# A change to a kernel

A Trainium2 kernel in raw Bass. Each change is traced through the code before it is run; then its result is given, and at the end why.

## The inputs

From the reference program:

~~~python
D_MODEL = 1024
BATCH = 1
SEQ = 1024
DEPTH = 1
CHUNK = 64
GDN_HEADS = 4
GDN_DK = 128
GDN_DV = 128
GDN_QK = GDN_HEADS * GDN_DK
GDN_VW = GDN_HEADS * GDN_DV
CONV_K = 4
FX_HEADS = 8
FX_DH = 64
FX_W = FX_HEADS * FX_DH
Q_BLOCK = 128
PEER_HEADS = 8
PEER_NKEYS = 128
PEER_DKEY = 256
PEER_TOPK = 16
PEER_NEXPERTS = PEER_NKEYS * PEER_NKEYS
PEER_TOKEN_BLOCK = 128
DEEPNORM_ALPHA = (2.0 * DEPTH) ** 0.25
DEEPNORM_BETA = (8.0 * DEPTH) ** -0.25
IN_SIZES = (GDN_QK, GDN_QK, GDN_VW, GDN_VW, GDN_HEADS, GDN_HEADS, FX_W, FX_W, FX_W, FX_HEADS, D_MODEL, D_MODEL)
IN_WIDTH = sum(IN_SIZES)
IN_VALUE_SEGMENTS = (2, 8)
kernel_name = 'hybrid_gdn_fox_peer_deepnorm'
_drawn_inputs = setup_inputs
def setup_inputs(seed: int = 0) -> dict:
    key = jax.random.key(seed)
    ks = jax.random.split(key, 20)
    f32 = jnp.float32
    L = DEPTH
    beta = DEEPNORM_BETA
    col_scale = np.ones((IN_WIDTH,), np.float32)
    off = np.cumsum((0,) + IN_SIZES)
    for seg in IN_VALUE_SEGMENTS:
        col_scale[off[seg]:off[seg + 1]] = beta
    nrm = jax.random.normal
    x = nrm(ks[0], (BATCH, SEQ, D_MODEL), f32)
    w_in = nrm(ks[1], (L, D_MODEL, IN_WIDTH), f32) * (D_MODEL ** -0.5) * jnp.asarray(col_scale)
    gdn_conv_w = nrm(ks[2], (L, CONV_K, 2 * GDN_QK + GDN_VW), f32) * (CONV_K ** -0.5)
    gdn_a_log = jnp.log(jax.random.uniform(ks[3], (L, GDN_HEADS), f32, 1.0, 16.0))
    dt = jnp.exp(jax.random.uniform(ks[4], (L, GDN_HEADS), f32, math.log(1e-3), math.log(1e-1)))
    gdn_dt_bias = dt + jnp.log(-jnp.expm1(-dt))
    gdn_norm_w = 1.0 + 0.02 * nrm(ks[5], (L, GDN_DV), f32)
    fox_f_bias = 2.0 + 0.1 * nrm(ks[6], (L, FX_HEADS), f32)
    w_out_gdn = nrm(ks[7], (L, GDN_VW, D_MODEL), f32) * (GDN_VW ** -0.5) * beta
    w_out_fox = nrm(ks[8], (L, FX_W, D_MODEL), f32) * (FX_W ** -0.5) * beta
    w_o = nrm(ks[9], (L, D_MODEL, D_MODEL), f32) * (D_MODEL ** -0.5) * beta
    ln1_g = 1.0 + 0.02 * nrm(ks[10], (L, D_MODEL), f32)
    ln1_b = 0.02 * nrm(ks[11], (L, D_MODEL), f32)
    peer_wq = nrm(ks[12], (L, D_MODEL, PEER_HEADS * PEER_DKEY), f32) * (D_MODEL ** -0.5)
    peer_keys = nrm(ks[13], (L, PEER_HEADS, 2, PEER_NKEYS, PEER_DKEY // 2), f32) * ((PEER_DKEY // 2) ** -0.5)
    peer_u = nrm(ks[14], (L, PEER_NEXPERTS, D_MODEL), f32) * (D_MODEL ** -0.5)
    peer_v = nrm(ks[15], (L, PEER_NEXPERTS, D_MODEL), f32) * beta
    ln2_g = 1.0 + 0.02 * nrm(ks[16], (L, D_MODEL), f32)
    ln2_b = 0.02 * nrm(ks[17], (L, D_MODEL), f32)
    return {'x': x, 'w_in': w_in, 'gdn_conv_w': gdn_conv_w, 'gdn_a_log': gdn_a_log, 'gdn_dt_bias': gdn_dt_bias, 'gdn_norm_w': gdn_norm_w, 'fox_f_bias': fox_f_bias, 'w_out_gdn': w_out_gdn, 'w_out_fox': w_out_fox, 'w_o': w_o, 'ln1_g': ln1_g, 'ln1_b': ln1_b, 'peer_wq': peer_wq, 'peer_keys': peer_keys, 'peer_u': peer_u, 'peer_v': peer_v, 'ln2_g': ln2_g, 'ln2_b': ln2_b}
def setup_inputs(seed=0):
    import zlib
    import numpy as np
    out = dict(_drawn_inputs(seed))
    spreads = {}
    factors = {'gdn_norm_w': 4.391, 'fox_f_bias': 35.928, 'ln2_g': 8.16, 'ln2_b': 8.214}
    for name, (base, spread) in spreads.items():
        noise = np.random.default_rng([zlib.crc32(name.encode()), seed]).standard_normal(out[name].shape)
        drawn = base * np.exp(spread * noise) if base else spread * noise
        out[name] = __import__('jax').numpy.asarray(drawn.astype(out[name].dtype))
    for name, factor in factors.items():
        out[name] = (out[name] * factor).astype(out[name].dtype)
    return out
~~~

## The kernel

This version passes the check below. Parts that the changes do not touch are left out, as marked.

~~~python
import concourse.bass as bass
from concourse import mybir
from contextlib import ExitStack
F32 = mybir.dt.float32
U32 = mybir.dt.uint32
ALU = mybir.AluOpType
ACT = mybir.ActivationFunctionType
AX = mybir.AxisListType
D = 1024
SEQ = 1024
P = 128
KB = D // P
T = 256
NB = SEQ // T
TT = T // P
NT = SEQ // P
# ... lines 17 to 19 left out
PH = 8
TOPK = 16
SEL = PH * TOPK
ALPHA = 2.0 ** 0.25
NEG = -3.0e38
ROWS = 96
BETA0, FOX0 = 32, 64
LEVELS = 6
# ... lines 28 to 38 stand in the diff
DELTA = [u for c in range(TT) for u in
         ([] if c else [("nrm", 0)]) + [("prod", c)] + [v for l in range(LEVELS) for v in [("lev", LEVELS * c + l)] + ([("og", c - 1)] if c and l == 1 else [])]
         + [("wu", c), ("ws", c), ("o", c)]] + [("og", TT - 1)]
# ... lines 42 to 46 left out
def order():
# ... lines 48 to 51 left out
    units = [(kind, 0, i) for kind, i in early]
    done = 0
    for n, (kind, i) in enumerate(DELTA[1:]):
# ... lines 55 to 57 left out
        if (kind, i) in gates:
            m = 2 * gates.index((kind, i))
            half = (len(here) + 1) // 2
# ... lines 61 to 63 left out
    for b in range(NB):
# ... lines 65 to 74 left out
        after = PROJECT if b + 1 < NB else []
        done = 0
        choose = CHOOSE if b else PASSES[0]
        for n, (kind, i) in enumerate(choose):
            units.append((kind, b, i))
            upto = min(len(after), max(0, (n - 1) * len(after) // (len(choose) - 4)))
# ... lines 81 to 91 stand in the diff
    return SHARE[kind] * (1.0 + 0.7 * b if kind in ("att", "ato") else 1.0)
def phase_step(toks, n, f):
# ... lines 94 to 101 stand in the diff
    dots, toks = [0], [0]
    ready, run, lately = 0, 0.0, 0
    for n, (kind, b, i) in enumerate(UNITS):
        if kind == "sel":
            ready, lately = T * b + TOPK * i, 0
        if kind == "idx":
            ready = T * (b + 1) if b else P * (i + 1)
        lately += 1
        if n <= first:
            want = max(0, ready - TOPK) + round(TOPK * lately / 7) if ready else 0
        else:
            run += share(kind, b) if n < alone else 0.0
# ... lines 114 to 132 stand in the diff
            ready = VSECOND + (P - LAG - VSECOND) * max(0, dots[s] - SECOND) // (T - SECOND)
# ... lines 134 to 152 stand in the diff
    place, upos, vpos = 0, [], []
    for s in range(1, len(dots)):
        du, dv = dots[s] - dots[s - 1], toks[s] - toks[s - 1]
        assert du + dv <= NR
        for i in range(max(du, dv)):
            if i < du:
                upos.append(place)
                place += 1
# ... lines 161 to 186 stand in the diff
    if name == "pq":
        return 0, n % 3, 9 * P
    if name in ("mix", "wo"):
# ... lines 190 to 195 left out
def item_loads():
    count, value = {}, {}
    for b in range(NB):
        merge = [("mix", i) for i in range(8)] if b else [("gt", i) for i in range(8)] + [("mo", i) for i in range(8)]
        for name, n in PITEMS + merge + [("wo", 0), ("wo", 1)] + [("pq", n) for n in range(16)]:
# ... lines 201 to 208 stand in the diff
    return range(TT) if b else range(i // PH, i // PH + 1)
# ... lines 210 to 216 stand in the diff
            return ctx.enter_context(nc.sbuf_tensor(name, shape, dt))
        def sem(name):
            return ctx.enter_context(nc.semaphore(name))
        def sems(name, n=2):
            return [sem(f"{name}{i}") for i in range(n)]
        def dram(name, *shape):
            return nc.dram_tensor(name, list(shape), F32, kind="Internal").ap()
        banks = ctx.enter_context(nc.psum_tensor("banks", [P, 8 * 512], F32))
        B = [banks[:, 512 * i:512 * (i + 1)] for i in range(8)]
# ... lines 226 to 229 left out
        d_h1 = dram("d_h1", SEQ, D)
        ident = sb("ident", [P, P])
# ... lines 232 to 244 left out
        ln2B = sb("ln2B", [P, 2, D])
        iota16 = sb("iota16", [P, TOPK])
        wslot = sb("wslot", [P, 2, 4096])
        eidx = sb("eidx", [P, 2 * TT, PH, TOPK], U32)
        idxT = sb("idxT", [P, 2 * TT, P], U32)
        gate = sb("gate", [P, 2 * TT, PH, TOPK])
        ring = sb("ring", [P, NR, D])
        h_cur = sb("h_cur", [P, 3, D])
        dots = sb("dots", [P, 2, SEL])
        wgt = sb("wgt", [P, SEL])
        wide32 = sb("wide32", [P, 32 * 8 * PHASE + 20])
        pst, pmv = sb("pst", [P, 2, 6]), sb("pmv", [P, 2])
        arena = sb("arena", [P, ARENA])
        class Region:
            def __init__(self, at):
                self.at = at
            def take(self, *shape, rows=P):
                n = 1
                for s in shape:
                    n *= s
                v = arena[0:rows, self.at:self.at + n]
                self.at += n
                assert self.at <= ARENA, self.at
                if len(shape) == 2:
                    v = v.rearrange("p (a b) -> p a b", a=shape[0])
                if len(shape) == 3:
                    v = v.rearrange("p (a b c) -> p a b c", a=shape[0], b=shape[1])
                return v
# ... lines 273 to 282 left out
        sm = [r.take(T, rows=ROWS) for _ in range(6)]
# ... lines 284 to 290 left out
        after_rows = r.at
        h1T = r.take(KB, T)
        qp = r.take(2, T)
        sc = r.take(2, TT, P)
        tv, ti, tf = (r.take(2, TT, TOPK) for _ in range(3))
        cand = r.take(TT, NCAND)
        eq = Region(0).take(2 * TT * TOPK, TOPK)
        bv, bi = (r.take(TT, TOPK) for _ in range(2))
        gsum, top1 = r.take(TT, PH), r.take(TT)
        pos, fab = (r.take(2, TT, TOPK) for _ in range(2))
        eidf = r.take(TT, SEL)
        st, mv = r.take(2, 6), r.take(2)
# ... lines 303 to 316 left out
        eidf1 = part(864, 1, SEL)
        kept = ln2B[:, :, :].rearrange("p k (i j c) -> p (k i) j c", j=2, c=P)
        PICK = [(tv0, ti0, tf0, cand0, bv0, bi0, gsum0, pos0, fab0, top10, eq0)] + [
# ... lines 320 to 325 stand in the diff
        sq = Region(r.at).take(8, T)
        MT, QK = r.take(GH, P), r.take(GH, P)
        X, Tm = r.take(GH, P), r.take(GH, P)
        Pm = r.take(GH, P)
        MS = r.take(2, GH, P)
        kbg, u, wT = kbT, Tm, Pm
# ... lines 332 to 379 left out
        s_w = [sems(f"s_w{i}_", 4) for i in range(2)]
# ... lines 381 to 383 left out
        s_smE, s_smU, s_smL, s_smX = (sem(n) for n in ("s_smE", "s_smU", "s_smL", "s_smX"))
        s_rows, s_rowst, s_rT, s_rTe, s_gb = (sem(n) for n in ("s_rows", "s_rowst", "s_rT", "s_rTe", "s_gb"))
        g = {k: sem("g_" + k) for k in (
# ... lines 387 to 389 left out
        s_fev, s_fkst, s_fvst = sems("s_fev"), sems("s_fkst"), sem("s_fvst")
        s_att, s_qa = sems("s_att"), sem("s_qa")
        s_S, s_sc, s_ex = sems("s_S"), sems("s_sc"), sems("s_ex")
        s_T, s_Te, s_O, s_Oe, s_On = sem("s_T"), sem("s_Te"), sem("s_O"), sem("s_Oe"), sem("s_On")
        s_OT, s_OTe = sem("s_OT"), sem("s_OTe")
        s_ga, s_gb2, s_sga, s_sg, s_yb, s_mix = (sems(n) for n in ("s_ga", "s_gb2", "s_sga", "s_sg", "s_yb", "s_mix"))
        s_var, s_std, s_h1, s_h1st = sem("s_var"), sem("s_std"), sem("s_h1"), sem("s_h1st")
        s_hT, s_hTe = sem("s_hT"), sem("s_hTe")
# ... lines 398 to 414 stand in the diff
        PB = 25
        MIXED = {"sm": 1, "conv": 2, "z": 14, "fqk": 16, "fv": 24}
        def projected(b, kind, i):
            return PB * b + MIXED[kind] + i
        @block.sync
        def _(sp):
# ... lines 421 to 425 left out
            def fetch(name, n):
                half, q, size = home(name, n)
# ... lines 428 to 436 left out
            def sm_(b, i):
                sp.wait_ge(s_proj, projected(b, "sm", 0))
                next_items(b, 0, 1)
            def conv(b, c):
# ... lines 441 to 533 left out
            def wo(b, i):
# ... lines 535 to 543 left out
            def ln_(b, tt):
                if tt == TT - 1:
                    sp.wait_ge(s_h1, TT * (b + 1))
                    sp.dma_start(d_h1[b * T:(b + 1) * T, :].rearrange("(t p) d -> p t d", p=P), h1).then_inc(s_h1st, 16)
            def scored(b, i):
                sp.wait_ge(s_scr, PH * b + i + 1)
# ... lines 550 to 552 left out
            def top(b, n):
                if n == 0:
                    scored(b, 0)
# ... lines 556 to 561 stand in the diff
            for dst, src in ((cw[:, :, :], conv_w), (bias_c[:, :], bias96), (alog_c[:, :], alog96),
                             (normB[:, :], norm_w.to_broadcast([P, P]))):
                sp.dma_start(dst, src).then_inc(s_cst, 16)
# ... lines 565 to 571 stand in the diff
            for n in range(3):
                sp.wait_ge(s_out[n], 16 * len(range(n, NT, 3)))
        @block.gpsimd
        def _(pool):
# ... lines 576 to 592 left out
            for l in range(LEVELS + 1):
# ... lines 594 to 602 left out
                pool.drain()
                pool.affine_select(out=w, in_=w, compare_op=ALU.is_gt, fill=0.0, base=s,
                                   pattern=[[2 * s, nb], [0, s]], channel_multiplier=-1)
# ... lines 606 to 614 stand in the diff
                    pool.wait_ge(s_vq, V_AT[BEFORE[p]] // 4 + 1)
            def gather_u(k):
                n, c = divmod(k, SEL)
                if c % TOPK == 0:
                    pool.wait_ge(s_sel, chosen(n // TT, PH * n * (n < TT) + c // TOPK))
                place_free(UPOS[k])
                if k >= NU:
                    pool.wait_ge(s_dot, k - NU + 1)
# ... lines 623 to 627 left out
            def gather_v(k):
# ... lines 629 to 633 left out
                if k % 4 == 0 and k // 4 >= NQ:
                    pool.wait_ge(s_vq, k // 4 - NQ + 1)
                pool.indirect_dma_start(
                    out=place(VPOS[k]), out_offset=None, in_=ev,
# ... lines 638 to 643 stand in the diff
                        gather_u(us[i])
                    if i < len(vs):
                        gather_v(vs[i])
        @block.scalar
        def _(act):
            act.wait_ge(s_cst, 16 * 4)
            act.activation(alog_c[:, :], alog_c[:, :], ACT.Exp).then_inc(s_cst2, 1)
            def spread(n, f):
                at = 128 * PHASE * (f % 2)
                act.activation(wide32[:, at:at + 128 * PHASE].rearrange("p (j i r) -> p j i r", j=4, i=PHASE)[:, :, :, 27],
# ... lines 654 to 676 stand in the diff
                        act.activation(wgt[:, :], dots[:, n % 2, :], ACT.Gelu).then_inc(s_gel, 1)
                    for f in range(2, 32 // PHASE):
                        if s == phase_step(TOKS, n, f):
                            act.wait_ge(s_vq, 32 * n + PHASE * (f - 1))
                            spread(n, f)
                    if s == SUMMED[n] + 1:
                        act.wait_ge(s_yv, n + 1)
                        act.activation(pmv[:, 1:2], pmv[:, 1:2], ACT.Sqrt).then_inc(s_ys, 1)
                    if s == SUMMED[n] + 2:
                        act.wait_ge(s_y, n + 1)
                        act.dma_start(out[n * P:(n + 1) * P, :], h_cur[:, n % 3, :]).then_inc(s_out[n % 3], 16)
            def sv(b, i):
# ... lines 689 to 693 left out
            def conv(b, c):
# ... lines 695 to 883 left out
            def top(b, n):
# ... lines 885 to 890 left out
            def sel(b, i):
                bv, gsum, top1 = PICK[b][4], PICK[b][6], PICK[b][9]
                e0 = (TT * b + tiles(b, i)[0]) % (2 * TT)
                act.wait_ge(s_gx, chosen(b, i))
                if b >= 2 and i == 0:
                    act.wait_ge(s_wm, TT * (b - 1))
# ... lines 897 to 902 left out
            def cand_(b, i):
                if i + 1 < PH:
                    scores(PH * b + i + 1)
            def idx(b, i):
                if b == 0:
# ... lines 908 to 927 stand in the diff
            dve.wait_ge(s_cst, 16 * 4)
            dve.wait_ge(s_cst2, 1)
            dve.tensor_scalar(alog_c[:, :], alog_c[:, :], -1.0, None, ALU.mult)
# ... lines 931 to 947 left out
            def moments(v, stats, mean_var):
                for k in range(2):
                    dve.bn_stats(stats[:, k, :], v[:, k * 512:(k + 1) * 512])
                dve.drain()
                dve.bn_aggr(mean_var[:, 0:2], flat(stats[:, :, :]))
                dve.drain()
                return dve.tensor_scalar(mean_var[:, 1:2], mean_var[:, 1:2], 1e-5, None, ALU.add)
            def normed(v, gb, mean_var):
                dve.reciprocal(mean_var[:, 1:2], mean_var[:, 1:2])
                dve.drain()
                dve.tensor_scalar(v, v, mean_var[:, 0:1], mean_var[:, 1:2], ALU.subtract, ALU.mult)
                dve.drain()
                dve.tensor_tensor(v, v, gb[:, 0, :], ALU.mult)
# ... lines 961 to 967 stand in the diff
                        dve.wait_ge(s_ln2, 32)
                        normed(y, ln2B, pmv).then_inc(s_y, 1)
                    if s == SUMMED[n] + 1:
                        dve.wait_ge(s_vq, (P // 4) * (n + 1))
                        for k in range(2):
                            last = dve.scalar_tensor_tensor(y[:, k * 512:(k + 1) * 512], y[:, k * 512:(k + 1) * 512],
                                                            ALPHA, BY[k][:, :], ALU.mult, ALU.add)
                        last.then_inc(s_yev, 1)
                        dve.drain()
                        moments(y, pst, pmv).then_inc(s_yv, 1)
                    if s == DOTTED[n] + 1:
                        dve.wait_ge(s_gel, n + 1)
                        dve.tensor_tensor(wgt[:, :], wgt[:, :], gate[:, n % (2 * TT), :, :].rearrange("p h k -> p (h k)"),
                                          ALU.mult).then_inc(s_wm, 1)
                for k in range(DOTS[s - 1], DOTS[s]):
                    n, c = divmod(k, SEL)
                    if c == 0:
                        dve.wait_ge(s_h[n % 3], 16 * (n // 3 + 1))
                        dve.wait_ge(s_gel, max(0, n - 1))
                        if n >= 2:
# ... lines 988 to 997 stand in the diff
                dve.wait_ge(s_rowst, 16 * b)
                V, A, E, U, L, XS = sm
                dve.tensor_scalar(V, B[4][0:ROWS, 0:T], bias_c[:, :], None, ALU.add)
                dve.memset(onesr, 1.0)
                dve.drain()
                dve.scalar_tensor_tensor(A, V, -1.0, V, ALU.mult, ALU.max).then_inc(s_smE, 1)
                dve.wait_ge(s_smX, b + 1)
                dve.tensor_scalar(U, E, 1.0, None, ALU.add).then_inc(s_smU, 1)
# ... lines 1006 to 1125 left out
                dve.tensor_tensor(flat(vn), flat(u), B[3][:, :], ALU.subtract).then_inc(g["vn"], 1)
# ... lines 1127 to 1140 left out
                dve.tensor_tensor(flat(o), flat(o), zs[:, c, :], ALU.mult).then_inc(g["og"], 1)
# ... lines 1142 to 1176 left out
            def wo(b, i):
# ... lines 1178 to 1182 left out
                dve.scalar_tensor_tensor(part, part, ALPHA, B[4 + tt][:, :], ALU.mult, ALU.add).then_inc(s_natev[tt], 1)
            def ln_(b, tt):
                dve.drain()
                moments(h1[:, tt, :], st, mv).then_inc(s_var, 1)
                dve.wait_ge(s_std, TT * b + tt + 1)
                normed(h1[:, tt, :], ln1B, mv).then_inc(s_h1, 1)
            def top(b, n):
                i, j = divmod(n, 2)
                tv, ti = PICK[b][0:2]
                if j == 0:
                    dve.wait_ge(s_sce, PH * b + min(i, PH - 1) + 1)
                dve.drain()
                last = top16([(sc[:, j, tt, :] if i < PH else kept[:, i - PH, j, :], tv[:, j, k, :], ti[:, j, k, :])
# ... lines 1196 to 1202 stand in the diff
                dve.wait_ge(s_gxe, chosen(b, i))
# ... lines 1204 to 1211 stand in the diff
                nt = len(tiles(b, i))
                dve.drain()
                tail = TOPK // 2
# ... lines 1215 to 1227 left out
            def sel(b, i):
                tv, ti, tf, cand, bv, bi, _, pos, fab, _, eq = PICK[b]
                nt = len(tiles(b, i))
                e0 = (TT * b + tiles(b, i)[0]) % (2 * TT)
                eidf_ = eidf if b else EIDF[i // PH]
                c = i % PH
                fa, fb, far = fab[:, 0, :, :], fab[:, 1, :, :], pos[:, 0, :, :]
# ... lines 1235 to 1244 left out
                dve.drain()
                hot = eq.rearrange("p (l a) i -> p l a i", a=TOPK)
                dve.tensor_tensor(hot, hot, tf.rearrange("p k t i -> p (k t) i")[:, :, None, :].to_broadcast([P, 2 * nt, TOPK, TOPK]), ALU.mult)
# ... lines 1248 to 1269 stand in the diff
                        pe.transpose(BY[0][:, 0:P], wgt[:, :], ident[:, :]).then_inc(s_wT, 1)
                for q in range(TOKS[s - 1] // 4, TOKS[s] // 4):
                    n, m = divmod(q, 32)
                    if m % PHASE == 0:
                        pe.wait_ge(s_w32, 32 // PHASE * n + m // PHASE + 1)
                    pe.wait_ge(s_quad[q % NQ], 64 * (q // NQ + 1))
                    for k in range(2):
                        for j in range(4):
                            at = 32 * (4 * PHASE * (m // PHASE % 2) + PHASE * j + m % PHASE) + 27 - m
                            last = pe.matmul(BY[k][32 * j:32 * j + 32, :], wide32[:, at:at + 32],
                                             place(VPOS[4 * q + j])[:, k * 512:(k + 1) * 512],
                                             start=(m == 0), stop=(m == 31))
                    last.then_inc(s_vq, 1)
            def arrived(b, name, n):
                half, q, size = home(name, n)
                pe.wait_ge(s_w[half][q], 16 * LOADS[b, name, n])
            def block_mm(bank, w, rhs, nk=KB, k0=0):
                for k in range(nk):
                    last = pe.matmul(bank, w[:, k0 + k, :], rhs[:, k, :], start=(k == 0), stop=(k == nk - 1))
                return last
# ... lines 1290 to 1544 left out
            def scores(b, i):
                pe.wait_ge(s_pqe, PH * b + i + 1)
                pe.wait_ge(s_sce, PH * b + i)
                for j in range(2):
                    w = item("pq", 2 * i + j, 9)
                    for tt in range(TT):
                        at = (j * TT + tt) * P
# ... lines 1552 to 1554 left out
            def top(b, n):
                if n == 0:
                    pe.wait_ge(s_hTe, TT * (b + 1))
# ... lines 1558 to 1561 left out
            def cand_(b, i):
                if i + 1 < PH:
                    scores(b, i + 1)
            def idx(b, i):
                if b == 0:
                    pe.wait_ge(s_sel, PH * (i + 1))
                    if i:
# ... lines 1569 to 1587 stand in the diff
    import concourse.bacc as bacc
    from concourse.bass_utils import run_bass_kernel_spmd
    def blocks(w, width):
# ... lines 1591 to 1603 left out
    arrays = {
# ... lines 1605 to 1617 left out
        "bias96": bias,
        "alog96": alog,
        "norm_w": np.asarray(gdn_norm_w)[0:1],
# ... lines 1621 to 1626 stand in the diff
           for k, v in arrays.items()}
    out = nc.dram_tensor("out", (SEQ, D), F32, kind="ExternalOutput").ap()
    build(nc, out=out, **aps)
    r = run_bass_kernel_spmd(nc, [{"in_" + k: v for k, v in arrays.items()}], core_ids=[0])
    return r.results[0]["out"].reshape(1, SEQ, D)
~~~

## The check

Each version is built for the chip and then run in the instruction-level simulator with its race detector on. The run must end, and the outputs must be finite and agree with the reference within bounds. A version can fail by a data race, a semaphore race, a deadlock, NaN or inf, wrong values, a read of memory that it has not written, or a refusal by the build. The simulator fills memory that was never written with NaN and refuses most reads of bytes that still belong to an earlier tile.

## Change 1, to the kernel above

~~~diff
--- before.py
+++ after.py
@@ -28,11 +28,18 @@
 MA = (FH // 2) * 2 * TT
 ARENA = 16134
 NR = 18
-NX = 9
+NG = NT - TT
+LAST = NB - 1
+CH = 32
+GT = 8
+EV = 2 * GT
+NS = 8
+LENT = list(range(8, 16))
 NU, NQ = 16, 8
 PHASE = 4
 LAG = 8
 SECOND, VSECOND = 160, 64
+ENDS = 40
 NCAND = 2 * TOPK // 2 + (TOPK - 1) * TOPK // 2
 PROJECT = ([("sm", 0), ("sv", 0)] + [("conv", c) for c in range(13)] + [("z", 0), ("z", 1), ("rT", 0)]
            + [("fqk", c) for c in range(8)] + [("fv", 0), ("fv", 1)])
@@ -81,11 +88,12 @@
             units += [(k, b + 1, j) for k, j in after[done:upto]]
             done = max(done, upto)
         assert done == len(after)
+    units += [("gx", LAST, 0)] + [("dg", LAST, i) for i in range(T // EV)] + [("de", LAST, p) for p in range(P // 2)] + [("dy", LAST, 0)]
     return units
 UNITS = order()
 SHARE = {"sm": 1.0, "sv": 7.0, "nrm": 6.0, "conv": 3.5, "z": 5.0, "rT": 1.5, "fqk": 3.5, "fv": 5.0, "prod": 12.0, "lev": 5.0, "wu": 4.0,
          "ws": 3.0, "o": 4.0, "og": 8.0, "att": 2.5, "ato": 1.5, "ot": 4.0, "mix": 9.0, "wo": 6.0, "ln": 9.0,
-         "top": 3.5, "cand": 6.5, "sel": 6.5, "idx": 3.0}
+         "top": 3.5, "cand": 6.5, "sel": 6.5, "idx": 3.0, "gx": 3.0, "dg": 2.4, "de": 3.6, "dy": 0.0}
 def share(kind, b):
     if b == 0 and kind in ("top", "cand", "sel"):
         return SHARE[kind] / 2
@@ -94,8 +102,7 @@
     return next(s for s in range(len(toks)) if toks[s] >= P * n + 4 * PHASE * (f - 1)) + 1
 def pace():
     first = UNITS.index(("idx", 0, 0))
-    last = UNITS.index(("idx", NB - 1, 0))
-    alone = UNITS.index(("top", NB - 1, 0))
+    alone = UNITS.index(("de", LAST, ENDS))
     total = sum(share(kind, b) for kind, b, i in UNITS[first + 1:alone])
     second = UNITS.index(("att", 1, 0))
     levels = sum(share(kind, b) for kind, b, i in UNITS[first + 1:second])
@@ -114,19 +121,14 @@
             if n < second:
                 want = P + round((SECOND - P) * run / levels)
             else:
-                want = SECOND + round((T * (NB - 1) - SECOND) * (run - levels) / (total - levels))
+                want = SECOND + round((P * NG - SECOND) * (run - levels) / (total - levels))
         dots.append(max(dots[-1], min(want, ready, dots[-1] + 8)))
-    while dots[-1] < P * NT:
-        dots.append(min(P * NT, dots[-1] + 4))
-    dots += [P * NT] * 56
+    assert dots[-1] == P * NG
     opened = next(s for s in range(len(dots)) if dots[s] >= P) + 1
     for s in range(1, len(dots)):
         edge = P * (toks[-1] // P + 1)
-        ready = dots[s] - P - LAG if dots[s] < P * NT else toks[-1] + 4
-        step = 4
-        if alone < s <= last + 1:
-            begin = toks[alone]
-            ready, step = begin + round((T * (NB - 1) - begin) * (s - alone) / (last + 1 - alone)), 8
+        ready = dots[s] - P - LAG if dots[s] < P * NG else toks[-1] + 8
+        step = 8 if s > alone else 4
         if s <= second:
             ready = VSECOND * (s - opened) // (second - opened) if s > opened else 0
         elif dots[s] < T:
@@ -134,19 +136,19 @@
         if toks[-1] % P == 0 and (dots[max(0, s - 3)] < edge or toks[max(0, s - 3)] < toks[-1]):
             ready = toks[-1]
         toks.append(max(toks[-1], min(ready // 4 * 4, edge, toks[-1] + step)))
-    assert toks[-1] == P * NT and toks[-5] == P * NT
-    dotted = [next(s for s in range(len(dots)) if dots[s] >= P * (n + 1)) for n in range(NT)]
-    begun = [next(s for s in range(len(toks)) if toks[s] > P * n) for n in range(NT)]
-    summed = [next(s for s in range(len(toks)) if toks[s] >= P * (n + 1)) for n in range(NT)]
-    for n in range(NT):
+    assert toks[-1] == P * NG and toks[-5] == P * NG
+    dotted = [next(s for s in range(len(dots)) if dots[s] >= P * (n + 1)) for n in range(NG)]
+    begun = [next(s for s in range(len(toks)) if toks[s] > P * n) for n in range(NG)]
+    summed = [next(s for s in range(len(toks)) if toks[s] >= P * (n + 1)) for n in range(NG)]
+    for n in range(NG):
         for f in range(2, 32 // PHASE):
             assert phase_step(toks, n, f) < next(s for s in range(len(toks)) if toks[s] > P * n + 4 * PHASE * f)
     fetch = []
-    for n in range(NT):
+    for n in range(NG):
         stored = UNITS.index(("sel", n // TT, 0)) + 1
         late = next(s for s in range(len(dots)) if dots[s] >= P * (n - 1) + 64) if n else 0
         fetch.append(max(stored, late))
-    for n in range(NT):
+    for n in range(NG):
         assert begun[n] > dotted[n] and (n == 0 or begun[n] > summed[n - 1])
         assert n < 3 or fetch[n] >= summed[n - 3] + 2
         assert fetch[n] <= next(s for s in range(len(dots)) if dots[s] > P * n)
@@ -161,26 +163,27 @@
             if i < dv:
                 vpos.append(place)
                 place += 1
+    assert summed[-1] + 2 < len(UNITS) and summed[NT - 4] + 2 < UNITS.index(("de", LAST, P // 2 - 14))
     return dots, toks, dotted, begun, summed, fetch, upos, vpos
 DOTS, TOKS, DOTTED, BEGUN, SUMMED, FETCH, UPOS, VPOS = pace()
 U_AT, V_AT = {p: k for k, p in enumerate(UPOS)}, {p: k for k, p in enumerate(VPOS)}
 def slots():
-    begin = UNITS.index(("top", NB - 1, 0)) + 1
     at = UPOS + VPOS
-    wide = min([UPOS[k] for k in range(DOTS[begin], P * NT)] + [VPOS[k] for k in range(TOKS[begin], P * NT)])
+    begin = UNITS.index(("dg", LAST, 8))
+    lent = min([UPOS[k] for k in range(DOTS[begin], P * NG)] + [VPOS[k] for k in range(TOKS[begin], P * NG)])
     turns, slot, before, held = list(range(NR)), [], [], {}
     for p in range(len(at)):
-        if p == wide:
-            turns = list(range(NR, NR + NX)) + turns
+        if p == lent:
+            turns = [n for n in turns if n not in LENT]
         n = turns.pop(0)
         turns.append(n)
         slot.append(n)
         before.append(held.get(n))
         held[n] = p
-    return slot, before, wide
+    last = [held[n] for n in LENT]
+    return slot, before, max([U_AT[p] + 1 for p in last if p in U_AT] + [0]), max([V_AT[p] // 4 + 1 for p in last if p in V_AT] + [0])
 WEIGHED = [s - 1 for s in BEGUN]
-SLOT, BEFORE, WIDE = slots()
-PLACED = UNITS.index(("idx", NB - 1, 0)) + 1
+SLOT, BEFORE, LENT_DOTS, LENT_QUADS = slots()
 PITEMS = ([("sm", 0)] + [("qkv", c) for c in range(12)] + [("z", q) for q in range(4)]
           + [("fqk", c) for c in range(8)] + [("fv", q) for q in range(4)])
 def home(name, n):
@@ -201,8 +204,8 @@
             half, q, _ = home(name, n)
             count[half, q] = count.get((half, q), 0) + 1
             value[b, name, n] = count[half, q]
-    return value
-LOADS = item_loads()
+    return value, count
+LOADS, LOADED = item_loads()
 def chosen(b, i):
     return PH * (b + 1) + i + 1 if b else i + 1
 def tiles(b, i):
@@ -210,7 +213,7 @@
 def transposed(n):
     return n // TT + 2 if n >= TT else n + 1
 def build(nc, x, xT, w_qkv, w_z, w_sm, w_fqk, w_fv, w_mix, w_out, w_pq, conv_w, bias96, alog96,
-          norm_w, ln, eu, ev, out):
+          norm_w, ln, eu, ev, euT, out):
     ctx = ExitStack()
     with ctx:
         def sb(name, shape, dt=F32):
@@ -320,6 +323,15 @@
             (tv, ti, tf, cand, bv, bi, gsum, pos, fab, top1, eq)] * (NB - 1)
         EIDF = [eidf[:, 0:1, :], eidf1]
         assert r.at <= ARENA - 2 * GH * P
+        fb8 = r.take(TT, SEL)
+        abT = r.take(2, T)
+        gT = r.take(T)
+        iota = r.take(P)
+        hotB = [Region(at).take(GT, P) for at in (0, D * (NS + 1))]
+        hotA = [qp[:, k, :].rearrange("p (a b) -> p a b", a=GT) for k in range(2)]
+        act8 = [Region(after_rows + KB * T + 2 * T + 512 * k).take(2, T) for k in range(2)]
+        G = [wslot[:, :, :].rearrange("p h (a t) -> p (h a) t", t=T),
+             ring[:, LENT[0]:LENT[-1] + 1, :].rearrange("p s (a t) -> p (s a) t", t=T)]
         r = Region(after_z)
         nr = Region(r.at).take(8, T)
         kd, kbT, vn, qg, egB, DT, DTs, vb = (r.take(GH, P) for _ in range(8))
@@ -398,17 +410,20 @@
         s_pq, s_pqe, s_scr, s_sce, s_top = (sem(n) for n in ("s_pq", "s_pqe", "s_scr", "s_sce", "s_top"))
         s_gx, s_gxe, s_sel, s_iT, s_ixT = (sem(n) for n in ("s_gx", "s_gxe", "s_sel", "s_iT", "s_ixT"))
         s_urow, s_quad, s_dot, s_vq = sems("s_urow", NU), sems("s_quad", NQ), sem("s_dot"), sem("s_vq")
-        s_hp, s_gel, s_wm, s_wT, s_w32, s_yev = (sem(n) for n in ("s_hp", "s_gel", "s_wm", "s_wT", "s_w32", "s_yev"))
+        s_iota = sem("s_iota")
+        s_gn, s_gxt, s_gxv, s_hot, s_gm, s_gev, s_ds, s_dgl, s_dw, s_dv = (
+            g[k] for k in ("og", "t0p", "rt", "kbg", "ws", "wte", "o", "t0", "vn", "wu"))
+        DONE = TT * NB
+        s_gel, s_wm, s_wT, s_w32, s_yev = (sem(n) for n in ("s_gel", "s_wm", "s_wT", "s_w32", "s_yev"))
         s_yv, s_ys, s_y, s_out, s_h = sem("s_yv"), sem("s_ys"), sem("s_y"), sems("s_out", 3), sems("s_hc", 3)
         block = ctx.enter_context(nc.Block())
         def flat(v):
             return v.rearrange("p a b -> p (a b)")
         def place(p):
-            if SLOT[p] < NR:
-                return ring[:, SLOT[p], :]
-            return arena[:, D * (SLOT[p] - NR + 1):D * (SLOT[p] - NR + 2)]
-        hp = [banks[:, 1024 * (1 + k):1024 * (2 + k)] for k in range(2)]
-        assert D * (NX + 1) <= after_rows and 32 % (2 * PHASE) == 0
+            return ring[:, SLOT[p], :]
+        def stream(j):
+            return arena[:, D * (j % NS + 1):D * (j % NS + 2)]
+        assert D * (NS + 2) <= after_rows and 32 % (2 * PHASE) == 0
         def weights(name, n):
             half, q, size = home(name, n)
             return wslot[:, half, q * size:(q + 1) * size]
@@ -556,6 +571,25 @@
             def cand_(b, i):
                 if i + 1 < PH:
                     scored(b, i + 1)
+            def rows_of(j):
+                a = j // 2
+                sp.dma_start(stream(j), ev[a * P:(a + 1) * P, :] if j % 2 else euT[a]).then_inc(s_w[j % NS // 4][j % 4], 16)
+            def gx(b, i):
+                sp.wait_ge(s_hTe, TT * NB)
+                sp.wait_ge(s_h1st, 16 * NB)
+                for j in range(NS):
+                    rows_of(j)
+            def de(b, p):
+                for k in range(2):
+                    a = 2 * p + k
+                    if 2 * a + NS < 2 * P:
+                        sp.wait_ge(s_ds, DONE + a + 1)
+                        rows_of(2 * a + NS)
+                for k in range(2):
+                    a = 2 * p + k
+                    if 2 * a + NS < 2 * P:
+                        sp.wait_ge(s_dv, DONE + a + 1)
+                        rows_of(2 * a + NS + 1)
             fetch_xT(0)
             for item in range(2):
                 fetch(*PITEMS[item])
@@ -565,7 +599,7 @@
             for item in range(2, 4):
                 fetch(*PITEMS[item])
             work = {"sm": sm_, "conv": conv, "z": z, "fqk": fqk, "rT": rT, "prod": prod, "wu": wu, "att": att, "gt": gt,
-                    "ot": ot, "mix": mix, "wo": wo, "ln": ln_, "top": top, "cand": cand_}
+                    "ot": ot, "mix": mix, "wo": wo, "ln": ln_, "top": top, "cand": cand_, "gx": gx, "de": de}
             for kind, b, i in UNITS:
                 if kind in work:
                     work[kind](b, i)
@@ -606,9 +640,6 @@
             pool.drain()
             pool.memset(wide32[:, :], 0.0).then_inc(s_const, 1)
             def place_free(p):
-                if p == WIDE:
-                    pool.wait_ge(s_hTe, TT * NB)
-                    pool.wait_ge(s_h1st, 16 * NB)
                 if BEFORE[p] in U_AT:
                     pool.wait_ge(s_dot, U_AT[BEFORE[p]] + 1)
                 elif BEFORE[p] in V_AT:
@@ -638,6 +669,10 @@
                     in_offset=bass.IndirectOffsetOnAxis(ap=idxT[:, n % (2 * TT), t:t + 1], axis=0),
                 ).then_inc(s_quad[k // 4 % NQ], 16)
             for s in range(1, len(DOTS)):
+                if UNITS[s - 1] == ("top", LAST, 0):
+                    pool.wait_ge(g["oT"], TT * NB)
+                    pool.wait_ge(g["S"], TT * NB)
+                    pool.iota(iota, [[1, P]], base=0, channel_multiplier=0, allow_small_or_imprecise_dtypes=True).then_inc(s_iota, 1)
                 us, vs = range(DOTS[s - 1], DOTS[s]), range(TOKS[s - 1], TOKS[s])
                 for i in range(max(len(us), len(vs))):
                     if i < len(us):
@@ -654,23 +689,18 @@
                                dots[:, n % 2, :].rearrange("p (j m) -> p j m", j=4)[:, :, PHASE * f:PHASE * (f + 1)],
                                ACT.Copy).then_inc(s_w32, 1)
             def experts(s):
-                for n in range(NT):
+                for n in range(NG):
                     if s == WEIGHED[n]:
                         act.wait_ge(s_wT, n + 1)
                         act.activation(dots[:, n % 2, :], BY[0][:, 0:P], ACT.Copy)
                         act.drain()
                         for f in range(2):
                             spread(n, f)
-                for n in range(NT):
+                for n in range(NG):
                     if s == FETCH[n]:
                         act.wait_ge(s_h1st, 16 * (n // TT + 1))
                         act.wait_ge(s_out[n % 3], 16 * (n // 3))
                         act.dma_start(h_cur[:, n % 3, :], d_h1[n * P:(n + 1) * P, :]).then_inc(s_h[n % 3], 16)
-                    if n >= NT - TT and s == max(FETCH[n], PLACED):
-                        act.wait_ge(s_h[n % 3], 16 * (n // 3 + 1))
-                        for k in range(2):
-                            last = act.activation(hp[n % 2][:, k * 512:(k + 1) * 512], h_cur[:, n % 3, k * 512:(k + 1) * 512], ACT.Copy)
-                        last.then_inc(s_hp, 1)
                     if s == DOTTED[n]:
                         act.wait_ge(s_dot, SEL * (n + 1))
                         act.wait_ge(s_wT, n)
@@ -908,20 +938,63 @@
                     act.wait_ge(s_iT, i + 1)
                     act.activation(idxT[:, i, :], B[5 * i][:, 0:P], ACT.Copy).then_inc(s_ixT, 1)
                     return
+                if b == LAST:
+                    return
                 act.wait_ge(s_iT, b + 2)
                 if b >= 2:
                     act.wait_ge(s_vq, (P // 4) * TT * (b - 1))
                 act.activation(idxT[:, TT * b % (2 * TT):TT * b % (2 * TT) + TT, :],
                                B[0][:, 0:TT * P].rearrange("p (a b) -> p a b", a=TT), ACT.Copy).then_inc(s_ixT, 1)
-            work = {"sv": sv, "conv": conv, "z": z, "rT": rT, "fqk": fqk, "fv": fv, "nrm": nrm, "prod": prod, "lev": lev, "wu": wu,
+            def gx(b, i):
+                act.wait_ge(s_gxt, DONE + 1)
+                act.activation(flat(abT), B[2][:, :], ACT.Copy)
+                act.activation(gT, B[3][:, 0:T], ACT.Copy).then_inc(s_gxv, 1)
+            def gates_of(n):
+                c, i = divmod(n, T // EV)
+                if n == T // EV:
+                    act.wait_ge(s_dot, LENT_DOTS)
+                    act.wait_ge(s_vq, LENT_QUADS)
+                if c >= 2:
+                    act.wait_ge(s_dw, DONE + CH // 2 * (c - 1))
+                act.wait_ge(s_gm, DONE + 2 * (n + 1))
+                act.activation(G[c % 2][:, :, EV * i:EV * (i + 1)].rearrange("p a t -> p t a"),
+                               B[1][:, :].rearrange("p (t a) -> p t a", t=EV), ACT.Copy).then_inc(s_gev, 1)
+            def gelu_of(p):
+                act.wait_ge(s_ds, DONE + 2 * (p + 1))
+                if p >= 2:
+                    act.wait_ge(s_dv, DONE + 2 * (p - 1))
+                act.activation(flat(act8[p % 2]), B[0][:, :], ACT.Gelu).then_inc(s_dgl, 1)
+            def dg(b, i):
+                gates_of(i)
+            def de(b, p):
+                if p == 0:
+                    gelu_of(0)
+                if p + 1 < P // 2:
+                    gelu_of(p + 1)
+                if p + CH // 2 < P // 2:
+                    gates_of(p + CH // 2)
+                if p == P // 2 - 14:
+                    for n in range(NG, NT):
+                        act.wait_ge(s_h1st, 16 * NB)
+                        act.wait_ge(s_out[n % 3], 16 * (n // 3))
+                        act.dma_start(h_cur[:, n % 3, :], d_h1[n * P:(n + 1) * P, :]).then_inc(s_h[n % 3], 16)
+            def dy(b, i):
+                for t in range(TT):
+                    act.wait_ge(s_yv, NG + t + 1)
+                    v = (mv, pmv)[t]
+                    act.activation(v[:, 1:2], v[:, 1:2], ACT.Sqrt).then_inc(s_ys, 1)
+                for t in range(TT):
+                    n = NG + t
+                    act.wait_ge(s_y, n + 1)
+                    act.dma_start(out[n * P:(n + 1) * P, :], h_cur[:, n % 3, :]).then_inc(s_out[n % 3], 16)
+            work = {"gx": gx, "dg": dg, "de": de, "dy": dy,
+                    "sv": sv, "conv": conv, "z": z, "rT": rT, "fqk": fqk, "fv": fv, "nrm": nrm, "prod": prod, "lev": lev, "wu": wu,
                     "o": o_, "og": og_, "att": att, "ato": ato, "ot": ot, "gt": gt, "mix": mix, "ln": ln_, "top": top,
                     "sel": sel, "idx": idx, "cand": cand_}
             for s, (kind, b, i) in enumerate(UNITS):
                 if kind in work:
                     work[kind](b, i)
                 experts(s + 1)
-            for s in range(len(UNITS) + 1, len(DOTS)):
-                experts(s)
         @block.vector
         def _(dve):
             dve.wait_ge(s_const, 1)
@@ -961,7 +1034,7 @@
                 dve.drain()
                 return dve.tensor_tensor(v, v, gb[:, 1, :], ALU.add)
             def experts(s):
-                for n in range(NT):
+                for n in range(NG):
                     y = h_cur[:, n % 3, :]
                     if s == SUMMED[n] + 2:
                         dve.wait_ge(s_ys, n + 1)
@@ -988,10 +1061,8 @@
                             dve.wait_ge(s_w32, 32 // PHASE * (n - 1))
                     dve.wait_ge(s_urow[k % NU], 16 * (k // NU + 1))
                     row = place(UPOS[k])
-                    if n >= NT - TT and c == 0:
-                        dve.wait_ge(s_hp, n - (NT - TT) + 1)
                     dve.tensor_tensor_reduce(
-                        out=row, in0=row, in1=h_cur[:, n % 3, :] if n < NT - TT else hp[n % 2], scale=1.0, scalar=0.0,
+                        out=row, in0=row, in1=h_cur[:, n % 3, :], scale=1.0, scalar=0.0,
                         op0=ALU.mult, op1=ALU.add, accum_out=dots[:, n % 2, c:c + 1]).then_inc(s_dot, 1)
             def sv(b, i):
                 dve.wait_ge(s_proj, projected(b, "sm", 0))
@@ -1196,7 +1267,7 @@
                               for k, tt in enumerate(tiles(b, i))])
                 if j == 1 and i < PH:
                     last.then_inc(s_top, 1)
-            def gated(b, i):
+            def gated(b, i, signal):
                 gsum = PICK[b][6]
                 nt = len(tiles(b, i))
                 e0 = (TT * b + tiles(b, i)[0]) % (2 * TT)
@@ -1204,8 +1275,10 @@
                 dve.reciprocal(gsum, gsum)
                 dve.drain()
                 v = gate[:, e0:e0 + nt, :, :].rearrange("p t h k -> p (t h) k")
-                dve.tensor_tensor(v, v, gsum.rearrange("p t h -> p (t h)")[:, :, None].to_broadcast([P, nt * PH, TOPK]),
-                                  ALU.mult)
+                last = dve.tensor_tensor(v, v, gsum.rearrange("p t h -> p (t h)")[:, :, None].to_broadcast([P, nt * PH, TOPK]),
+                                         ALU.mult)
+                if signal:
+                    last.then_inc(s_gn, 1)
                 dve.drain()
             def cand_(b, i):
                 tv, ti, tf, cand, bv, bi, _, pos = PICK[b][0:8]
@@ -1248,22 +1321,66 @@
                 dve.drain()
                 dve.tensor_reduce(fab.rearrange("p k t i -> p (k t i)"), eq, AX.X, ALU.add)
                 dve.drain()
+                if b == LAST:
+                    dve.tensor_copy(eidf[:, :, c * TOPK:(c + 1) * TOPK], fa)
+                    dve.tensor_copy(fb8[:, :, c * TOPK:(c + 1) * TOPK], fb).then_inc(s_sel, 1)
+                    return
                 dve.scalar_tensor_tensor(eidf_[:, :, c * TOPK:(c + 1) * TOPK], fa, float(P), fb, ALU.mult, ALU.add)
                 dve.scalar_tensor_tensor(eidx[:, e0:e0 + nt, c, :], fa, float(P), fb, ALU.mult, ALU.add).then_inc(s_sel, 1)
             def idx(b, i):
-                gated(b, PH * i + PH - 1)
-            work = {"sv": sv, "conv": conv, "nrm": nrm, "prod": prod, "lev": lev, "wu": wu, "ws": ws, "o": o_, "og": og_, "att": att, "ot": ot,
+                gated(b, PH * i + PH - 1, b == LAST)
+            def gx(b, i):
+                dve.wait_ge(s_iota, 1)
+                dve.wait_ge(s_gxv, DONE + 1)
+            def hots(n):
+                c, i = divmod(n, T // GT)
+                at = slice(GT * i, GT * (i + 1))
+                if n >= 2:
+                    dve.wait_ge(s_gm, DONE + n - 1)
+                dve.tensor_tensor(hotB[n % 2], abT[:, 1, at, None].to_broadcast([P, GT, P]),
+                                  iota[:, None, :].to_broadcast([P, GT, P]), ALU.is_equal)
+                dve.tensor_tensor(hotA[n % 2], abT[:, 0, at, None].to_broadcast([P, GT, CH]),
+                                  iota[:, None, CH * c:CH * (c + 1)].to_broadcast([P, GT, CH]), ALU.is_equal)
+                dve.drain()
+                dve.tensor_tensor(hotA[n % 2], hotA[n % 2], gT[:, at, None].to_broadcast([P, GT, CH]), ALU.mult).then_inc(s_hot, 1)
+            def dg(b, i):
+                for k in range(2):
+                    hots(2 * i + k)
+            def de(b, p):
+                c, i = divmod(p, CH // 2)
+                dve.wait_ge(s_dgl, DONE + p + 1)
+                if i == 0:
+                    dve.wait_ge(s_gev, DONE + (T // EV) * (c + 1))
+                dve.tensor_tensor(act8[p % 2], act8[p % 2], G[c % 2][:, 2 * i:2 * i + 2, :], ALU.mult).then_inc(s_dw, 1)
+                if p + CH // 2 < P // 2:
+                    for k in range(2):
+                        hots(2 * (p + CH // 2) + k)
+            def dy(b, i):
+                dve.wait_ge(s_dv, DONE + P)
+                stats = [(st, mv), (pst, pmv)]
+                for t in range(TT):
+                    n = NG + t
+                    y = h_cur[:, n % 3, :]
+                    dve.wait_ge(s_h[n % 3], 16 * (n // 3 + 1))
+                    for k in range(2):
+                        dve.scalar_tensor_tensor(y[:, k * 512:(k + 1) * 512], y[:, k * 512:(k + 1) * 512],
+                                                 ALPHA, B[2 + 2 * t + k][:, :], ALU.mult, ALU.add)
+                    dve.drain()
+                    moments(y, *stats[t]).then_inc(s_yv, 1)
+                for t in range(TT):
+                    dve.wait_ge(s_ys, NG + t + 1)
+                    normed(h_cur[:, (NG + t) % 3, :], ln2B, stats[t][1]).then_inc(s_y, 1)
+            work = {"gx": gx, "dg": dg, "de": de, "dy": dy,
+                    "sv": sv, "conv": conv, "nrm": nrm, "prod": prod, "lev": lev, "wu": wu, "ws": ws, "o": o_, "og": og_, "att": att, "ot": ot,
                     "gt": gt, "mix": mix, "wo": wo, "ln": ln_, "top": top, "cand": cand_, "sel": sel, "idx": idx}
             for s, (kind, b, i) in enumerate(UNITS):
                 if kind in work:
                     work[kind](b, i)
                 experts(s + 1)
-            for s in range(len(UNITS) + 1, len(DOTS)):
-                experts(s)
         @block.tensor
         def _(pe):
             def experts(s):
-                for n in range(NT):
+                for n in range(NG):
                     if s == WEIGHED[n]:
                         pe.wait_ge(s_wm, n + 1)
                         pe.wait_ge(s_yev, n)
@@ -1569,19 +1686,69 @@
                         pe.wait_ge(g["S"], TT * 2)
                     pe.transpose(B[5 * i][:, 0:P], EIDF[i][:, 0, :], ident[:, :]).then_inc(s_iT, 1)
                     return
+                if b == LAST:
+                    return
                 pe.wait_ge(s_sel, PH * (b + 2))
                 for tt in range(TT):
                     last = pe.transpose(B[0][:, tt * P:(tt + 1) * P], eidf[:, tt, :], ident[:, :])
                 last.then_inc(s_iT, 1)
-            work = {"sm": sm_, "conv": conv, "z": z, "rT": rT, "fqk": fqk, "fv": fv, "nrm": nrm, "prod": prod, "lev": lev, "wu": wu,
+            def gx(b, i):
+                pe.wait_ge(s_sel, PH * (NB + 1))
+                pe.wait_ge(s_gn, DONE + 1)
+                e0 = TT * LAST % (2 * TT)
+                for tt in range(TT):
+                    pe.transpose(B[2][:, tt * P:(tt + 1) * P], eidf[:, tt, :], ident[:, :])
+                    pe.transpose(B[2][:, (TT + tt) * P:(TT + tt + 1) * P], fb8[:, tt, :], ident[:, :])
+                    last = pe.transpose(B[3][:, tt * P:(tt + 1) * P], gate[:, e0 + tt, :, :].rearrange("p h k -> p (h k)"), ident[:, :])
+                last.then_inc(s_gxt, 1)
+            def gates_of(n):
+                if n == 0:
+                    pe.wait_ge(s_sce, PH * NB)
+                else:
+                    pe.wait_ge(s_gev, DONE + n)
+                for k in range(2):
+                    pe.wait_ge(s_hot, DONE + 2 * n + k + 1)
+                    for t in range(GT):
+                        at = CH * (GT * k + t)
+                        last = pe.matmul(B[1][:, at:at + CH], hotB[k][:, t, :], hotA[k][:, t, :], start=True, stop=True)
+                    last.then_inc(s_gm, 1)
+            def streamed(j):
+                pe.wait_ge(s_w[j % NS // 4][j % 4], 16 * (LOADED.get((j % NS // 4, j % 4), 0) + j // NS + 1))
+            def scores_of(p):
+                if p:
+                    pe.wait_ge(s_dgl, DONE + p)
+                for k in range(2):
+                    j = 2 * (2 * p + k)
+                    streamed(j)
+                    block_mm(B[0][:, T * k:T * (k + 1)], stream(j).rearrange("p (k c) -> p k c", k=KB), h1T).then_inc(s_ds, 1)
+            def dg(b, i):
+                gates_of(i)
+            def de(b, p):
+                if p == 0:
+                    pe.wait_ge(s_gxv, DONE + 1)
+                    scores_of(0)
+                if p + 1 < P // 2:
+                    scores_of(p + 1)
+                if p + CH // 2 < P // 2:
+                    gates_of(p + CH // 2)
+                pe.wait_ge(s_dw, DONE + p + 1)
+                for k in range(2):
+                    a = 2 * p + k
+                    j = 2 * a + 1
+                    streamed(j)
+                    for t in range(TT):
+                        for q in range(2):
+                            last = pe.matmul(B[2 + 2 * t + q][:, :], act8[p % 2][:, k, t * P:(t + 1) * P],
+                                             stream(j)[:, q * 512:(q + 1) * 512], start=(a == 0), stop=(a == P - 1))
+                    last.then_inc(s_dv, 1)
+            work = {"gx": gx, "dg": dg, "de": de,
+                    "sm": sm_, "conv": conv, "z": z, "rT": rT, "fqk": fqk, "fv": fv, "nrm": nrm, "prod": prod, "lev": lev, "wu": wu,
                     "ws": ws, "o": o_, "og": og_, "att": att, "ato": ato, "ot": ot, "gt": gt, "mix": mix, "wo": wo, "ln": ln_, "top": top,
                     "cand": cand_, "idx": idx}
             for s, (kind, b, i) in enumerate(UNITS):
                 if kind in work:
                     work[kind](b, i)
                 experts(s + 1)
-            for s in range(len(UNITS) + 1, len(DOTS)):
-                experts(s)
 def kernel(x, w_in, gdn_conv_w, gdn_a_log, gdn_dt_bias, gdn_norm_w, fox_f_bias, w_out_gdn, w_out_fox,
            w_o, ln1_g, ln1_b, peer_wq, peer_keys, peer_u, peer_v, ln2_g, ln2_b):
     import numpy as np
@@ -1621,6 +1788,7 @@
         "ln": np.ascontiguousarray(np.concatenate([ln1_g, ln1_b, ln2_g, ln2_b], 0)),
         "eu": np.ascontiguousarray(np.asarray(peer_u)[0]),
         "ev": np.ascontiguousarray(np.asarray(peer_v)[0]),
+        "euT": np.ascontiguousarray(np.asarray(peer_u)[0].reshape(128, 128, 8, 128).transpose(0, 3, 2, 1)).reshape(128, 128, 1024),
     }
     nc = bacc.Bacc("TRN2", target_bir_lowering=False, num_devices=1)
     aps = {k: nc.dram_tensor("in_" + k, v.shape, mybir.dt.from_np(v.dtype), kind="ExternalInput").ap()
~~~

### Trace

1. Hunks in order.
- Constants: NX goes; NG=6, LAST=3, CH=32, GT=8, EV=16, NS=8, LENT=8..15, ENDS=40 arrive.
- Units: gx, 16 dg, 64 de and one dy are appended.
- pace and slots: only 768 rows and tokens are gathered; eight ring slots are given up at dg 8.
- Arena: fb8, abT, gT and iota are new; hotB sits at 0 and 9216; hotA on qp; act8 on sc and after it; G[0] on wslot, G[1] on ring 8..15.
- Semaphores: s_iota replaces s_hp; ten `g` semaphores are reused past DONE=8.
- sp: `rows_of` streams euT/ev into arena 1024..9216 on s_w.
- pool: the WIDE waits go; an iota is added.
- act, DVE, PE: the dense path uses B[0] (scores), B[1] (gates), B[2..5] (sums).
- Host: euT.

2. Pacing asserts. de 40 is unit `alone`; len(UNITS)=alone+25. dots reach 768 at s=alone. toks is about 628 at alone-1, 632 at alone, 640 at alone+1. The edge test holds it for two steps, as toks[s-3]<640. Then 8 per step from alone+4 gives 768 at alone+19. `toks[-5]` is index alone+21: 768. summed[5]+2=alone+21<alone+25. summed[4]+2=alone+3, which is de 43, below de 50. The asserts agree with these counts.

3. Can ten slots wedge the pool? After the lend, a place waits for the holder ten places back. With u and v interleaved that is v[i-5], whose quad ends at latest at v[i-2], already issued. A u holder is freed by DVE row by row. No wait needs a later gather. Lent slots: act `gates_of(16)` waits `s_dot, LENT_DOTS` and `s_vq, LENT_QUADS`; both lie in steps before dg 8, so they are issued before de 0. G[1] is covered.

4. Streams. gx issues j=0..7. de(0) issues j=8,10 after s_ds 9,10, then j=9,11 after s_dv 9,10. Slot j%8 is reloaded only after its reader: `2*a+NS` after score a. Last: a=123 gives 254 and 255; a=124 gives 256, excluded. PE waits `16 * (LOADED + j//NS + 1)`; j=0 waits one load past the old count. Could stream 0's increments mix with an unfinished pq load? sp's cand 6 waits scored(3,7), which is s_scr 32, so PE has consumed pq 14 and 15. One load per semaphore is in flight. This closes.

5. Dense loop order, p=0, 16, 63.
- PE de(0): scores 0, then scores 1 waits dgl 9 (gelu 0, act de(0)). Gates 16 waits gev 24 (act dg 15) and hot 41,42 (DVE de(0) after its product). Then dw 9.
- Act de(0): gelu 0 waits ds 10, gelu 1 waits ds 12, gates 16 waits gm 42.
- p=16: act gates 32 has c=2 and waits dw 24, pairs 0..15, the readers of G[0]. DVE de(16) waits gev 8+32=40, gates 0..31. Good.
- p=63: only the product and sum; s_dv ends at 136, the value dy waits for.
No cycle appears.

6. Double buffers. act8[p%2] is rewritten after `DONE + 2 * (p - 1)`, the sum of p-2. B[0] is rewritten after dgl p. B[1] after gev n. hotB/hotA[n%2] after gm n-1, which is hot set n-2. B[2..5]: gx transposes into B[2] and B[3]; act copies them and PE waits s_gxv before the first sum. Each bank then holds one group, start at a=0. Groups in B[0] and B[1] end before the next start, as the Trainium skill's PSUM page requires of `first_mm`, which clears a whole bank's bits on the 32-partition quadrants that the matmul writes, here all four. The old hp banks were these same B[2..5], free after idx.

7. Shapes and values. G[0]: 2*4096=8192=32*256; G[1]: 8*1024=8192. B[1] column is 32*(8k+t), read as 16x32. hotA is 8x32=256, a row of qp. abT row 0 is fa (eidf), row 1 fb; hotB selects b on the output partitions, hotA·gate selects a. euT[a] is [r,k,b], so block_mm gives u[128a+b]·h1. ev rows 128a+b are contracted over b. For LAST eidf holds fa, not fa*128+fb, and idx returns on PE and act. The arithmetic matches gelu(u·h)*gate*v.

8. Overlay of act8. Offsets from after_rows: h1T 2048, qp 512, sc 512 (act8[0]); tv, ti, tf 192, cand 272, bv 32, 16 words of bi fill act8[1]. gsum, eidf, st and mv stay outside. These are dead once s_gxt has followed s_sel 40 and s_gn 9.

9. Arena end. Printed takes give after_rows+4016 through mv; new ones add 256+512+256+128=1152. It fits if after_rows<=10966, and it is at least 10240. The total cannot be formed since the rows' lines are left out. iota waits oT and S at 8 before it is written; DVE waits s_iota. fb8 is written by DVE in sel and read after s_sel.

10. Does hotB[1] at 9216..10240 meet the h1 store? DVE's hots wait s_iota, s_gxv and s_gm, none after s_h1st 64; sp alone waits that before gx. If h1 lay in those words, DVE's first write there would follow no wait for s_h1st 64.

11. Reused semaphores. The ten must each end at exactly 8. og and vn are printed with one increment per chunk; the other eight producers are left out. If one counted more, a wait would pass early.

12. Tail. h_cur slots 0 and 1 for n=6,7 wait s_out at 32, the stores of 3 and 4; DVE waits s_h at 48. s_yv reaches 7 and 8, s_ys and s_y the same. Sqrt on mv and Sqrt on pmv each follow their own moments. `gated` gained an argument; its printed caller, idx, passes it.

13. Weighing. No printed line fails. The riskiest new access is hotB[1] against the h1 store, open only through an unseen address; next are the counts of the reused semaphores. The riskiest new write that does close is the stream reload, closed by `sp.wait_ge(s_ds, DONE + a + 1)` for `2*a+NS` and by `sp.wait_ge(s_dv, DONE + a + 1)` for `2*a+NS+1`. The forecast is a pass, with a data race as the main alternative.

Verdict before the run: it passes the check (chance of passing: 66 in 100).

### Result

The version passed the check.

## Why change 1 passed

A near version failed with a data race:

~~~text
PsumBankConflict: PSUM bank conflict (core 0): Activation READ(banks) and the earlier PE WRITE(banks) both use PSUM bank 1, partitions 0-31, and nothing orders them: the earlier instruction is PE instruction #5489 and engine Activation is only synchronized with PE instructions through #5481.
Prior Instruction I-25531 :  PE Matmult out=[dt.float32@banks_set+992:[[4096, 128], [1, 32]]] in=[dt.float32@arena_set+13222:[[16134, 128], [1, 32]], dt.float32@arena_set+10112:[[16134, 128], [1, 128]]] start_tensor_calc=True stop_tensor_calc=True tile_size=(128, 128) tile_position=(0, 0)  update:S[g_ws]++1
[cut]
~~~

From that version to this one (the hunks that bear on the fault; 9 others are left out):

~~~diff
--- before.py
+++ after.py
@@ -423,5 +425,4 @@
             return arena[:, D * (j % NS + 1):D * (j % NS + 2)]
         assert D * (NS + 2) <= after_rows and 32 % (2 * PHASE) == 0
-        half = [[B[k][:, 256 * r:256 * (r + 1)] for r in range(2)] for k in range(2)]
         def weights(name, n):
             half, q, size = home(name, n)
@@ -945,28 +951,28 @@
                 act.activation(gT, B[3][:, 0:T], ACT.Copy).then_inc(s_gxv, 1)
             def gates_of(n):
-                c, i = divmod(n, T // GT)
-                if n == T // GT:
+                c, i = divmod(n, T // EV)
+                if n == T // EV:
                     act.wait_ge(s_dot, LENT_DOTS)
                     act.wait_ge(s_vq, LENT_QUADS)
                 if c >= 2:
-                    act.wait_ge(s_dw, DONE + CH * (c - 1))
-                act.wait_ge(s_gm, DONE + n + 1)
-                act.activation(G[c % 2][:, :, GT * i:GT * (i + 1)].rearrange("p a t -> p t a"),
-                               half[1][n % 2].rearrange("p (t a) -> p t a", t=GT), ACT.Copy).then_inc(s_gev, 1)
-            def gelu_of(a):
-                act.wait_ge(s_ds, DONE + a + 1)
-                if a >= 2:
-                    act.wait_ge(s_dv, DONE + a - 1)
-                act.activation(act8[a % 2], half[0][a % 2], ACT.Gelu).then_inc(s_dgl, 1)
+                    act.wait_ge(s_dw, DONE + CH // 2 * (c - 1))
+                act.wait_ge(s_gm, DONE + 2 * (n + 1))
+                act.activation(G[c % 2][:, :, EV * i:EV * (i + 1)].rearrange("p a t -> p t a"),
+                               B[1][:, :].rearrange("p (t a) -> p t a", t=EV), ACT.Copy).then_inc(s_gev, 1)
+            def gelu_of(p):
+                act.wait_ge(s_ds, DONE + 2 * (p + 1))
+                if p >= 2:
+                    act.wait_ge(s_dv, DONE + 2 * (p - 1))
+                act.activation(flat(act8[p % 2]), B[0][:, :], ACT.Gelu).then_inc(s_dgl, 1)
             def dg(b, i):
                 gates_of(i)
-            def de(b, a):
-                if a == 0:
+            def de(b, p):
+                if p == 0:
                     gelu_of(0)
-                if a + 1 < P:
-                    gelu_of(a + 1)
-                if a + CH < P:
-                    gates_of(a + CH)
-                if a == P - 28:
+                if p + 1 < P // 2:
+                    gelu_of(p + 1)
+                if p + CH // 2 < P // 2:
+                    gates_of(p + CH // 2)
+                if p == P // 2 - 14:
                     for n in range(NG, NT):
                         act.wait_ge(s_h1st, 16 * NB)
@@ -1697,37 +1705,41 @@
                 if n == 0:
                     pe.wait_ge(s_sce, PH * NB)
-                pe.wait_ge(s_hot, DONE + n + 1)
-                if n >= 2:
-                    pe.wait_ge(s_gev, DONE + n - 1)
-                for t in range(GT):
-                    last = pe.matmul(half[1][n % 2][:, CH * t:CH * (t + 1)], hotB[n % 2][:, t, :], hotA[n % 2][:, t, :],
-                                     start=True, stop=True)
-                last.then_inc(s_gm, 1)
+                else:
+                    pe.wait_ge(s_gev, DONE + n)
+                for k in range(2):
+                    pe.wait_ge(s_hot, DONE + 2 * n + k + 1)
+                    for t in range(GT):
+                        at = CH * (GT * k + t)
+                        last = pe.matmul(B[1][:, at:at + CH], hotB[k][:, t, :], hotA[k][:, t, :], start=True, stop=True)
+                    last.then_inc(s_gm, 1)
             def streamed(j):
                 pe.wait_ge(s_w[j % NS // 4][j % 4], 16 * (LOADED.get((j % NS // 4, j % 4), 0) + j // NS + 1))
-            def scores_of(a):
-                j = 2 * a
-                streamed(j)
-                if a >= 2:
-                    pe.wait_ge(s_dgl, DONE + a - 1)
-                block_mm(half[0][a % 2], stream(j).rearrange("p (k c) -> p k c", k=KB), h1T).then_inc(s_ds, 1)
+            def scores_of(p):
+                if p:
+                    pe.wait_ge(s_dgl, DONE + p)
+                for k in range(2):
+                    j = 2 * (2 * p + k)
+                    streamed(j)
+                    block_mm(B[0][:, T * k:T * (k + 1)], stream(j).rearrange("p (k c) -> p k c", k=KB), h1T).then_inc(s_ds, 1)
             def dg(b, i):
                 gates_of(i)
-            def de(b, a):
-                if a == 0:
+            def de(b, p):
+                if p == 0:
                     pe.wait_ge(s_gxv, DONE + 1)
                     scores_of(0)
-                if a + 1 < P:
-                    scores_of(a + 1)
-                if a + CH < P:
-                    gates_of(a + CH)
-                j = 2 * a + 1
-                streamed(j)
-                pe.wait_ge(s_dw, DONE + a + 1)
-                for t in range(TT):
-                    for k in range(2):
-                        last = pe.matmul(B[2 + 2 * t + k][:, :], act8[a % 2][:, t * P:(t + 1) * P],
-                                         stream(j)[:, k * 512:(k + 1) * 512], start=(a == 0), stop=(a == P - 1))
-                last.then_inc(s_dv, 1)
+                if p + 1 < P // 2:
+                    scores_of(p + 1)
+                if p + CH // 2 < P // 2:
+                    gates_of(p + CH // 2)
+                pe.wait_ge(s_dw, DONE + p + 1)
+                for k in range(2):
+                    a = 2 * p + k
+                    j = 2 * a + 1
+                    streamed(j)
+                    for t in range(TT):
+                        for q in range(2):
+                            last = pe.matmul(B[2 + 2 * t + q][:, :], act8[p % 2][:, k, t * P:(t + 1) * P],
+                                             stream(j)[:, q * 512:(q + 1) * 512], start=(a == 0), stop=(a == P - 1))
+                    last.then_inc(s_dv, 1)
             work = {"gx": gx, "dg": dg, "de": de,
                     "sm": sm_, "conv": conv, "z": z, "rT": rT, "fqk": fqk, "fv": fv, "nrm": nrm, "prod": prod, "lev": lev, "wu": wu,
~~~

The deciding place is bank 1, which PE fills and Activation empties. The rule is the skill's PSUM page and the message alike: two engines must be kept apart per bank and 32-partition quadrant, even on disjoint columns.

The near version cut each bank with `half`. PE waited `s_gev, DONE + n - 1` only for `n >= 2`, which freed its own half. Activation could still be reading the other half. The message fits exactly: offset 992 is column 480 of bank 1, so t=7 in the second half, and `in` offset 10112 is `hotB[1]` at t=7. Activation was synchronised through #5481, eight matmuls before #5489, so it was reading the previous group.

Here Activation reads all of `B[1]` after `s_gm, DONE + 2 * (n + 1)`, both halves written. PE starts the next group after `pe.wait_ge(s_gev, DONE + n)`, every earlier read done. `B[0]` had the same shape of risk. Gelu now waits `s_ds, DONE + 2 * (p + 1)`, and `scores_of` waits `s_dgl, DONE + p`. The near run names only bank 1; a bank 0 failure is not run.

On a chip. No chip run of this version is shown, and a pass in the simulator leaves that open.

The trace in hindsight. The forecast was right. Step 6 decided it: "B[0] is rewritten after dgl p. B[1] after gev n", with step 5's `gm 42` for gates 16. It treated this as buffer reuse and did not say that the whole bank must change hands, and step 13 ranked other accesses as riskier. Steps 9, 10 and 11 left questions on unprinted lines. If the arena is unchanged, the message's 13222 gives after_rows 10694, so step 9's total is 15862 of 16134. The pass settles, for the simulator, step 10's h1 store and step 11's counts.

To carry over. When two engines pass PSUM results through halves of one bank, check that each wait covers the other engine's access to the whole bank and quadrant, not only to the half being reused.
